# A change to a kernel

A Trainium2 kernel in raw Bass. Each change is traced through the code before it is run; then its result is given, and at the end why.

## The inputs

From the reference program:

~~~python
D_MODEL = 1024
BATCH = 1
SEQ = 256
DEPTH = 1
HEAD_DIM = 64
MIX_WIDTH = D_MODEL
FOX_WIDTH = MIX_WIDTH // 2
SB_WIDTH = MIX_WIDTH - FOX_WIDTH
N_FOX_HEADS = FOX_WIDTH // HEAD_DIM
N_SB_HEADS = SB_WIDTH // HEAD_DIM
IN_PROJ_WIDTH = 3 * FOX_WIDTH + 3 * SB_WIDTH + N_FOX_HEADS
Q_BLOCK = 128
N_MEM = 256
N_XATTN_HEADS = 4
XATTN_HEAD_DIM = D_MODEL // N_XATTN_HEADS
N_GROUPS = 4
EXPERTS_PER_GROUP = 4
N_EXPERTS = N_GROUPS * EXPERTS_PER_GROUP
TOP_K_IN_GROUP = 2
D_FF_EXPERT = D_MODEL // 4
EPS = 1e-6
DEPTH_2 = 2
GRID_W = 64
CTX_LEN = 256
F_GROUPS = 4
F_GROUP_DIM = D_MODEL // 16
F_WIDTH = F_GROUPS * F_GROUP_DIM
M_HEADS = 4
M_HEAD_DIM = 3 * D_MODEL // 32
M_WIDTH = M_HEADS * M_HEAD_DIM
M_CHUNK = 64
K_CONV = 5
A_HEADS = 4
A_NOPE = 64
A_ROPE = 32
A_V = 3 * D_MODEL // 32
A_WIDTH = A_HEADS * A_V
Q_LORA = D_MODEL // 4
KV_LORA = D_MODEL // 8
ROPE_THETA = 10000.0
MLP_HIDDEN = 4 * D_MODEL
MIX_WIDTH_2 = F_WIDTH + M_WIDTH + A_WIDTH
_drawn_inputs = setup_inputs
def setup_inputs(seed=0):
    out = dict(first_inputs(seed))
    for name, value in second_inputs(seed + 1).items():
        if name != "x":
            out[name + "_2"] = value
    return out
def setup_inputs(seed=0):
    import zlib
    import numpy as np
    out = dict(_drawn_inputs(seed))
    spreads = {}
    factors = {'norm_fox_out': 2.827,
     'norm_sb_out': 2.868,
     'norm_xattn': 8.0,
     'norm_mem': 8.0,
     'norm_ffn': 3.016,
     'b_router_group': 64.0,
     'b_router_expert': 6.702,
     'norm_final': 2.692,
     'g_norm1_2': 8.0,
     'g_norm2_2': 4.611,
     'g_mlstm_2': 27.814,
     'g_q_norm_2': 8.0,
     'g_kv_norm_2': 8.0}
    for name, (base, spread) in spreads.items():
        noise = np.random.default_rng([zlib.crc32(name.encode()), seed]).standard_normal(out[name].shape)
        drawn = base * np.exp(spread * noise) if base else spread * noise
        out[name] = __import__('jax').numpy.asarray(drawn.astype(out[name].dtype))
    for name, factor in factors.items():
        out[name] = (out[name] * factor).astype(out[name].dtype)
    return out
~~~

## The kernel

This version passes the check below. Parts that the changes do not touch are left out, as marked.

~~~python
from contextlib import ExitStack
import numpy as np
import concourse.bass as bass
from concourse import mybir
F32 = mybir.dt.float32
F32R = mybir.dt.float32r
ALU = mybir.AluOpType
ACT = mybir.ActivationFunctionType
AX_X = mybir.AxisListType.X
P = 128
D = 1024
KT = D // P
T = 256
TB = T // P
NF = 8
HD = 64
NX = 4
NE = 16
NL = 2
MH = 4
MD = 96
# ... lines 22 to 29 left out
CTX, LAT, ALL = slice(0, T), slice(T, 2 * T), slice(0, 2 * T)
# ... lines 31 to 54 left out
COL = {}
# ... lines 56 to 62 left out
N_LCOLS = 1408
# ... lines 64 to 69 left out
NORM, SQ_AT, ADD_AT, STEPS, HALVES = {}, {}, {}, {}, {}
_sq = _add = 0
for _i, (_name, _steps, _halves) in enumerate(NORM_LIST):
    NORM[_name], STEPS[_name], HALVES[_name] = _i, _steps, _halves
# ... lines 74 to 97 left out
def normed(name):
    if name in V_N:
        return "u_v", V_AT[name] + V_N[name]
    if name == "fin1":
        return "fin1_tile", KT
    return "norm_out", OUT_NORMS.index(name) + 1
# ... lines 104 to 122 left out
UNITS = [("fox", h, None) for h in range(NF)] + [("xat", h, None) for h in range(NX)]
for _l in range(NL):
    if _l == 0:
        UNITS += [(f"mctx{_l}", h, None) for h in range(MH)]
    UNITS += [(f"mlat{_l}", h, q) for h in range(MH) for q in range(TB)]
UNIT0 = {}
for _i, _u in enumerate(UNITS):
    UNIT0.setdefault(_u[0], _i)
class Jobs:
    def __init__(self):
        self.first, self.engines, self.counted = {}, [], []
    def add(self, phase, count, engine, counted=True):
# ... lines 135 to 137 left out
    def number(self, phase, j=0):
        return self.first[phase] + j
    def full(self, n):
        return self.counted[: n + 1].count(True)
    def emptied(self, n):
        engine = self.engines[n]
        if engine.startswith("mlstm"):
            return "ml_sum", MH * (int(engine[-1]) + 1)
        return f"job_emptied_{engine}", self.engines[: n + 1].count(engine)
JOBS = Jobs()
for _phase, _count, _engine in [("qk", 8, "act"), ("v", 4, "act"), ("xkv", 8, "act"), ("out1", 4, "dve"),
                                ("xq", 4, "act"), ("xo", 4, "dve")]:
    JOBS.add(_phase, _count, _engine)
JOBS.add("moe_y", 4, "dve", False)
for _l in range(NL):
    _w = 2 if _l == 0 else 1
    for _phase, _count, _engine in [("mqk", 8, "act"), ("mv", 4, "act"), ("mo", 4, "act"), ("cq", 2, "act"),
                                    ("ckv", 1, "act"), ("pf", 2, "act"), ("uq", 4, "act"), ("rot", 5, "dve"),
                                    ("kn", 4, "act"), ("va", 4, "act"),
                                    ("fa0", 2, "act"), ("fy0", 2, "act"), ("fa1", 2 * (_w - 1), "act"), ("fy1", 2 * (_w - 1), "act"),
# ... lines 158 to 164 stand in the diff
            if name not in sems:
                sems[name] = stack.enter_context(nc.semaphore(name))
            return sems[name]
        base = (nc.sbuf_base + 31) // 32 * 32
        top = [0]
        def at(name, shape, off, dtype=F32):
            n = int(np.prod(shape[1:]))
            return nc.alloc_sbuf_tensor_at(name, list(shape), dtype, offset=base + 4 * off)
# ... lines 173 to 177 left out
        lw = at("lw", [P, N_LCOLS], lw_at)
# ... lines 179 to 182 left out
        ul = at("ul", [P, KT, 2 * T], ul_at, F32R)
        uv = at("uv", [P, KT, 2 * T], ul_at)
        sq_at = take(5 * 512)
        sq = at("sq", [P, 5, 512], sq_at)
# ... lines 187 to 192 stand in the diff
        small = at("small", [P, 256], take(256))
        modv = at("modv", [P, 192], take(192))
        gmod = at("gmod", [P, 2 * NL, 16], take(64))
        macc = at("macc", [P, 2 * UNIT_TURN], take(16))
# ... lines 197 to 201 left out
        w0 = take(16464)
        assert base + 4 * top[0] <= nc.sbuf_top, (base + 4 * top[0], nc.sbuf_top)
        qk = at("qk", [P, 16, T], w0)
        v1 = at("v1", [P, TB, D], w0 + 4096)
        heads = at("heads", [P, KT, T], w0 + 6144)
        kx = at("kx", [P, KT, T], w0 + 8192)
        vx = at("vx", [P, TB, D], w0 + 10240)
        sbt = [at(f"sbt{i}", [P, 4, 512], w0 + 12288 + i * 2048) for i in range(2)]
        spent = at("spent", [P, 4, T], w0 + 12288)
        qx = at("qx", [P, KT, T], w0)
        gates = at("gates", [P, NE, T], w0)
        eg = at("eg", [P, 2, T], w0 + 4096)
        hidh = at("hidh", [P, 2, T], w0 + 4608, F32R)
        hidl = at("hidl", [P, 2, T], w0 + 5120, F32R)
        qkp = at("qkp", [MD, 8, TB, 260], w0)
        qa = at("qa", [MD, MH, 512], w0)
        ka = at("ka", [MD, MH, 512], w0 + 2048)
        ml = at("ml", [P, 8, 512], w0)
        qc = at("qc", [MD, 8, 512], w0 + 4160)
        mv = at("mv", [P, 4, MH, MD + 1], w0 + 8256)
        mo = at("mo", [MD, MH, 512], w0 + 9808)
        va = at("va", [P, 4, 384], w0 + 11856)
        yfh = at("yfh", [P, 2, 512], w0 + 11856, F32R)
        pf = at("pf", [P, 2, 512], w0 + 13392)
        yf = pf
        yfl = at("yfl", [P, 2, 512], w0 + 13392, F32R)
        cq = at("cq", [P, 2, 512], w0 + 14416)
# ... lines 229 to 234 stand in the diff
        prob = [sq[:, i, :] for i in range(2)]
        probT = [sq[:, 2 + i, :] for i in range(2)]
        fa = sq[:, 0:2, :].rearrange("p a (b c) -> p a b c", b=TB)
        rows = [rows_buf[32 * d:32 * d + MH] for d in range(2)]
        pair = [stack.enter_context(nc.psum_tensor(f"pair{i}", [P, 1024], F32)) for i in range(4)]
        bank = [pair[i // 2][:, 512 * (i % 2):512 * (i % 2) + 512] for i in range(8)]
        uh_f32 = at("uh_f32", [P, KT, 2 * T], uh_at)
        late_slot = [at("mod_w0", [P, 1024], lw_at), at("mod_w1", [P, 1024], sq_at + 2048)]
        late_c = at("mod_c", [P, 2, 1024], rows_at + 512)
        mod_w = [[uh_f32[:, 4 * k:4 * k + 4, CTX] for k in range(2)], [late_slot[k][:, :] for k in range(2)]]
        mod_c = [[uv[:, 4 * k:4 * k + 4, CTX] for k in range(2)], [late_c[:, k, :] for k in range(2)]]
        def tab(name, rows=P):
            a, n = COL[name]
            return table[0:rows, a:a + n]
        def ltab(name):
            a, n = LCOL[name]
            return lw[:, a:a + n]
        ident, ones = tab("ident"), tab("ones")
        row_ident = [ident[32 * d:32 * d + MH, 32 * d:32 * d + MH] for d in range(2)]
# ... lines 254 to 259 left out
            def link(self, ins):
                ins.then_inc(self.sem, 1)
                self.n += 1
                self.eng.wait_ge(self.sem, self.n if self.more is None else self.more + self.n)
# ... lines 264 to 268 left out
        def full(eng, phase, j=0):
            n = JOBS.number(phase, j)
            eng.wait_ge(S("job_full"), JOBS.full(n))
            return bank[n % 4]
        def emptied(ins, engine):
            ins.then_inc(S(f"job_emptied_{engine}"), 1)
        def wait_emptied(eng, phase, j):
            sem, count = JOBS.emptied(JOBS.number(phase, j))
# ... lines 277 to 279 left out
        def mlb(l, i):
            return JOBS.number(f"mlstm_{l}", i) % 4
        def ml_args(l, h, kb, d):
# ... lines 283 to 289 stand in the diff
        def _(sp):
            for t in range(4):
                sp.dma_start(res[:, 2 * t:2 * t + 2, LAT], x_in[:, 2 * t:2 * t + 2, :]).then_inc(S(f"x_in{t}"), 16)
            sp.dma_start(table[:, 0:N_EARLY], table_in[:, 0:N_EARLY]).then_inc(S("early_in"), 16)
            for s in range(RING):
                sp.dma_start(ring[:, s, :], w_stream[s]).then_inc(S(f"piece_in{s}"), 16)
            sp.dma_start(table[:, N_EARLY:], table_in[:, N_EARLY:]).then_inc(S("table_in"), 16)
            sp.dma_start(res[:, :, CTX], mem_in).then_inc(S("mem_in"), 16)
            sp.dma_start(lw[:, :], small_in[0]).then_inc(S("lw_in0"), 16)
            with sp.Fori(1, N_PIECES // RING) as i:
                for s in range(RING):
                    sp.wait_ge(S("w_lo"), i * RING + (s + 1 - RING))
                    sp.dma_start(ring[:, s, :], w_stream[i * RING + s]).then_inc(S(f"piece_in{s}"), 16)
            for s in range(N_PIECES % RING):
                n = N_PIECES // RING * RING + s
                sp.wait_ge(S("w_lo"), n + 1 - RING)
                sp.dma_start(ring[:, s, :], w_stream[n]).then_inc(S(f"piece_in{s}"), 16)
            sp.wait_ge(S("norm_out"), normed("fin2")[1])
# ... lines 308 to 310 left out
        def _(pool):
            pool.memset(spin[:, :].bitcast(F32), 1.0).then_inc(S("spin_set"), 1)
            pool.wait_ge(S("u_v"), normed("mem")[1])
            pool.dma_start(res[:, :, CTX], ctx_in).then_inc(S("ctx_in"), 16)
            pool.wait_ge(S("c_silu"), 1)
            pool.dma_start(c_rows, c_work[:, 0, :]).then_inc(S("c_out"), 16)
            pool.wait_ge(S("c_out"), 16)
            def mod_loads(l):
                c_all = c_rows.rearrange("(o r) k -> o (r k)", o=1)
                for k in range(2):
                    src = c_all[:, k * 1024:(k + 1) * 1024].to_broadcast([P, 1024])
# ... lines 322 to 324 left out
                for g in range(l * N_MOD, (l + 1) * N_MOD):
                    if g >= l * N_MOD + 2:
                        pool.wait_ge(S("mod_used"), g - 1)
                    src = mod_stream[g]
                    if l == 0:
                        src = src.rearrange("p (a b) -> p a b", a=4)
# ... lines 331 to 344 stand in the diff
                    pool.wait_ge(S("mod_used"), (l + 2) * N_MOD)
                    pool.dma_start(lw[:, :], small_in[l + 1]).then_inc(S(f"lw_in{l + 1}"), 16)
        @block.scalar
        def _(act):
            ch = Chain(act, "act_step")
            hi_at = [0]
            def hi_part(s, landed, used):
# ... lines 352 to 354 left out
                act.activation(wh[:, s, :], ring[:, s, :], ACT.Copy).then_inc(S("w_hi"), 1)
# ... lines 356 to 364 left out
            def square(name, t, src, p, n, after=True):
                if name.startswith("head"):
                    dst = sq[0:p, 4, 0:n]
                elif t == 0 and name not in LOOPED:
# ... lines 369 to 376 left out
            def root(name, p, n, width):
                i = NORM[name]
                act.wait_ge(S("norm_ms"), i + 1)
                if i:
                    sem, count = normed(NORM_LIST[i - 1][0])
                    act.wait_ge(S(sem), count)
                ch.link(act.activation(rstd[0:p, 0:n], norm_bank(name)[0:p, 0:n], ACT.Ln, bias=tab("eps")[0:p],
                                       scale=1.0 / width))
                act.activation(rstd[0:p, 0:n], rstd[0:p, 0:n], ACT.Exp, scale=-0.5).then_inc(S("norm_rstd"), 1)
# ... lines 386 to 410 left out
            def transposed(i):
# ... lines 412 to 414 left out
                act.activation(probT[i % 2], bank[6][:, :], ACT.Copy).then_inc(S("sm_pt"), 1)
            def log1p_rows(src, dst, sem_in, count, sem_out):
# ... lines 417 to 419 left out
                act.activation(dst, dst, ACT.Ln, bias=1.0).then_inc(S(sem_out), 1)
            act.preload_act_table_set("natural_log_exp_and_others")
            for t in range(4):
                act.wait_ge(S(f"x_in{t}"), 16)
# ... lines 424 to 428 left out
            act.activation(c_work[:, 0, :], tab("c16", 16), ACT.Exp, scale=-1.0).then_inc(S("c_exp"), 1)
            for s in range(8):
# ... lines 431 to 435 left out
                if s == 0:
                    act.wait_ge(S("mem_in"), 16)
# ... lines 438 to 458 left out
            for h in range(NF + 1):
                if h < NF:
# ... lines 461 to 466 left out
                    act.activation(t[:, 0, :], t[:, 0, :], ACT.Ln, bias=1.0).then_inc(S("sb_ln"), 1)
                if h >= 1:
                    g = h - 1
                    act.wait_ge(S("sb_arg"), g + 1)
                    act.activation(sbt[g % 2][:, 3, :], sbt[g % 2][:, 2, :], ACT.Exp).then_inc(S("sb_w"), 1)
# ... lines 472 to 508 left out
            act.activation(logit_rows[0:20, :], bank[6][0:20, 0:T], ACT.Identity,
                           bias=tab("b_route", 20)).then_inc(S("rt_rows"), 1)
# ... lines 511 to 515 left out
            act.activation(rt[:, :, 22:23], rt[:, :, 23:24], ACT.Exp).then_inc(S("rt_exp"), 1)
            for e in range(NE // 2):
                act.wait_ge(S("gate_full"), e + 1)
                act.activation(gates[:, 2 * e:2 * e + 2, :], bank[4 + e % 2][:, :].rearrange("p (a t) -> p a t", a=2),
                               ACT.Copy).then_inc(S("gate_in"), 1)
            split(S_MOE + 2)
            def moe_unit(i, k):
# ... lines 523 to 529 left out
                act.activation(hidh[:, a % 2, :], eg[:, a % 2, :], ACT.Copy).then_inc(S("moe_hi"), 1)
# ... lines 531 to 555 left out
            for l in range(NL):
# ... lines 557 to 559 left out
                if l == 0:
                    act.wait_ge(S("ctx_in"), 16)
# ... lines 562 to 588 left out
                for j in range(8):
                    cc = cols if j < 4 else ALL
                    act.wait_ge(S("conv_sum"), 8 * l + j + 1)
                    act.activation(qc[:, j, cc], qc[:, j, cc], ACT.Silu).then_inc(S("conv_done"), 1)
# ... lines 593 to 610 left out
                for d in range(2):
                    act.wait_ge(S("gcol_full"), 2 * l + d + 1)
                    act.activation(gcol[:, d, :, :], bank[4 + d][:, 0:16].rearrange("p (a b) -> p a b", a=4),
                                   ACT.Copy).then_inc(S("gcol_in"), 1)
# ... lines 615 to 641 left out
                for h in range(MH):
                    round_u(f"y_{l}", h, [(uh[0:MD, h, cols], ya[:, h, cols], None)],
                            ("sm_out", UNIT0[f"mlat{l}"] + TB * (h + 1)))
                for j in range(2):
                    round_u(f"y_{l}", MH + j, [(yfh[:, j, cols], yf[:, j, cols], None)],
                            JOBS.emptied(JOBS.number(f"fy1_{l}" if l == 0 else f"fy0_{l}", j)))
                def head_round(h):
                    round_u(f"y_{l}", MH + 2 + h, [(uh[0:MD, MH + h, cols], mo[:, h, cols], None)])
                def head_ln(h):
                    act.wait_ge(S("ml_v"), 4 * (l * MH + h + 1))
                    for d in range(2):
                        b = bank[mlb(l, 2 * (h % 2) + d)]
                        last = act.activation(den[d][:, cols], b[MD:MD + 1, cols], ACT.Abs)
                    ch.link(last)
                    for d in range(2):
                        act.activation(den[d][:, cols], den[d][:, cols], ACT.Ln,
                                       bias=table[MD:MD + 1, COL["tiny"][0]:COL["tiny"][0] + 1]).then_inc(S("ml_ln2"), 1)
                def head_exp(h):
                    for d in range(2):
                        act.wait_ge(S("ml_min"), 2 * (l * MH + h) + d + 1)
                        act.activation(den[d][:, cols], den[d][:, cols], ACT.Exp).then_inc(S("ml_rden"), 1)
                def head_square(h):
                    act.wait_ge(S("ml_sum"), l * MH + h + 1)
                    square(f"head_{l}_{h}", 0, quot[0][:, cols], MD, n)
                def exps(h, kb):
                    for d in range(2):
                        if kb >= 2 or l == 0:
                            act.wait_ge(S("ml_arg"), ml_args(l, h, kb, d))
                        if 4 * (l * MH + h) + kb >= 2:
                            act.wait_ge(S("ml_v"), 4 * (l * MH + h) + kb - 1)
                        bias = gcol[:, d, kb, h:h + 1]
                        e = sq[:, 2 * (kb % 2) + d, :]
# ... lines 674 to 707 stand in the diff
                for m in range(KT + lag):
                    if m < KT:
                        split(p0 + N_IN2 + min(m, KT - 2) + AHEAD)
                    if m >= lag:
# ... lines 712 to 714 left out
                root(f"n2_{l}", P, n, D)
                round_mod(l, 1)
                for half, name in enumerate("ab"):
                    pu = p0 + N_IN2 + N_OUT2 + half * 32
                    b0, f0 = JOBS.number(f"up{name}_{l}"), JOBS.full(JOBS.number(f"up{name}_{l}"))
                    h0 = (2 * l + half) * MC
                    split(pu + AHEAD - 1)
                    with act.Fori(0, MC // 4) as i:
                        for j in range(4):
                            split_turn(i, 4, pu, j + AHEAD, j + AHEAD)
                            act.wait_ge(S("job_full"), i * 4 + (f0 + j))
# ... lines 726 to 730 left out
                            act.wait_ge(S("job_emptied_act"),
                                        i * 4 + (JOBS.emptied(b0)[1] + j))
# ... lines 733 to 740 left out
                    else:
                        nxt = "n1_1" if l == 0 else "fin2"
                        turns = 4 if l < NL - 1 else 3
# ... lines 744 to 763 left out
        def _(pe):
            begun = []
            def mm(*operands, **flags):
                ins = pe.matmul(*operands, **flags)
                if begun:
                    begun.clear()
                    ins.then_inc(S("piece_used"), 1)
                return ins
            def claim(phase, j=0):
                n = JOBS.number(phase, j)
                if n >= 4:
                    sem, count = JOBS.emptied(n - 4)
                    pe.wait_ge(S(sem), count)
                return bank[n % 4]
# ... lines 778 to 794 left out
            def finish(ins):
                ins.then_inc(S("job_full"), 1)
# ... lines 797 to 799 left out
            def norm(name, p, n):
                before, after, spare = SPIN.get(name, (0, 0, 0))
                turn_over(before, spare)
                if STEPS[name] > 1:
                    end = ADD_AT[name] + STEPS[name] - (0 if name in LOOPED else 1)
                    pe.wait_ge(S("norm_add"), end)
                else:
                    pe.wait_ge(S("norm_sq"), SQ_AT[name] + 1)
                s = 4 if name.startswith("head") else 3
                for j in range(HALVES[name]):
                    last = mm(norm_bank(name)[0:p, 0:n], ones[0:p, 0:p], sq[0:p, s, j * n:(j + 1) * n],
                              start=(j == 0), stop=(j == HALVES[name] - 1))
                last.then_inc(S("norm_ms"), 1)
                turn_over(after, spare)
# ... lines 814 to 902 left out
            def weighted(i):
                kind, h, q = UNITS[i]
                pe.wait_ge(S("sm_pt"), i + 1)
                if i:
                    pe.wait_ge(S("sm_out"), i)
# ... lines 908 to 926 left out
            pe.wait_ge(S("table_in"), 16)
# ... lines 928 to 944 left out
            for h in range(NF + 2):
# ... lines 946 to 970 left out
                if h == 2:
                    pe.wait_ge(S("sm_out"), NF)
# ... lines 973 to 986 left out
            pe.wait_ge(S("norm_rstd"), NORM["fox"] + 1)
# ... lines 988 to 1053 left out
            for l in range(NL):
# ... lines 1055 to 1088 left out
                for d in range(2):
                    pe.wait_ge(S("ml_rows"), 2 * l + d + 1)
# ... lines 1091 to 1096 left out
                pe.wait_ge(S("norm_rstd"), NORM[f"cq_{l}"] + 1)
                norm(norm_ckv, P, 512)
                pe.wait_ge(S("norm_out"), normed(f"cq_{l}")[1])
# ... lines 1100 to 1113 left out
                pe.wait_ge(S("norm_out"), normed(f"ckv_{l}")[1])
                ukv = ltab("ukv")
                for h in range(MH):
                    b = claim(f"kn_{l}", h)
                    finish(mm(b[0:64, :], ukv[:, h * 64:(h + 1) * 64], ckv[:, :], start=True, stop=True))
                for j in range(4):
                    b = claim(f"va_{l}", j)
                    finish(mm(b[:, 0:384], ckv[:, j * P:(j + 1) * P], ukv[:, 256:640], start=True, stop=True))
                cn = tab("cn").rearrange("p (b n) -> p b n", b=2)
                sn = tab("sn").rearrange("p (b n) -> p b n", b=2)
                for s in range(n // T):
                    c0 = cols.start + s * T
                    for ft in range(2):
                        b = claim(f"fa{s}_{l}", ft)
                        wait_emptied(pe, f"pf_{l}", ft)
                        for nb in range(TB):
                            last = mm(b[:, nb * T:(nb + 1) * T], pf[:, ft, c0 + nb * P:c0 + (nb + 1) * P],
                                      tab("cdsd"), start=True, stop=True)
                        finish(last)
                    for ft in range(2):
                        b = claim(f"fy{s}_{l}", ft)
                        wait_emptied(pe, f"fa{s}_{l}", ft)
                        for nb in range(TB):
                            mm(b[:, 0:T], fa[:, ft, nb, 0:P], cn[:, nb, :], start=(nb == 0), stop=False)
                            last = mm(b[:, 0:T], fa[:, ft, nb, P:2 * P], sn[:, nb, :], start=False, stop=(nb == 1))
                        finish(last)
                pe.wait_ge(S("mla_keys"), l + 1)
                wait_emptied(pe, f"va_{l}", 3)
                units = range(UNIT0["mctx0"], UNIT0["mlat1"]) if l == 0 else range(UNIT0["mlat1"], len(UNITS))
                for i in range(units.start, units.stop + 2):
                    if i < units.stop:
                        scores(i)
                    if units.start < i <= units.stop:
                        transposes(i - 1)
                    if i >= units.start + 2:
# ... lines 1149 to 1162 stand in the diff
                        pe.wait_ge(S("ml_p"), kk - 1)
                    tc = cols if kb < 2 else LAT
                    mm(bank[4 + kb % 2][:, tc], qc[:, 4 + h, kb * P:(kb + 1) * P], qc[:, h, tc],
                       start=True, stop=True).then_inc(S("ml_s"), 1)
                def values(h, kb):
                    kk = 4 * (l * MH + h) + kb
                    pe.wait_ge(S("ml_p"), kk + 1)
                    tc = cols if kb < 2 else LAT
                    for d in range(2):
                        b = bank[mlb(l, 2 * (h % 2) + d)]
# ... lines 1173 to 1221 stand in the diff
                parts(s)
                pe.wait_ge(S("w_lo"), s + 2)
# ... lines 1224 to 1230 stand in the diff
                norm(f"head_{l}_{MH - 1}", MD, n)
                for m in range(2):
                    if m:
                        begun.append(s + m)
                    finish(output(early[m], m, KT - 1))
                for m in range(2, KT):
                    b = claim(f"out_{l}", m)
# ... lines 1238 to 1241 left out
                norm(f"n2_{l}", P, n)
                for half, name in enumerate("ab"):
                    pu = p0 + N_IN2 + N_OUT2 + half * 32
                    b0 = JOBS.number(f"up{name}_{l}")
                    e_dve, e_act = JOBS.emptied(b0 - 1)[1], JOBS.emptied(b0)[1]
                    if half == 0:
                        together(f"n2_{l}", pu, [(claim(f"upa_{l}", j)[:, 0:n], P, cols, True, "job_full")
                                                 for j in range(3)])
                        b = claim(f"upa_{l}", 3)
# ... lines 1251 to 1254 left out
                    with pe.Fori(1 if half == 0 else 0, MC // 4) as i:
                        for j in range(4):
# ... lines 1257 to 1262 left out
                            last.then_inc(S("job_full"), 1)
                    pd = pu + MC
                    b0 = JOBS.number(f"dn{name}_{l}")
# ... lines 1266 to 1268 left out
                    with pe.Fori(0, 4) as i:
                        for m in range(2):
# ... lines 1271 to 1279 left out
                            last.then_inc(S("job_full"), 1)
            norm("fin2", P, T)
        @block.vector
        def _(dve):
            ch = Chain(dve, "dve_step")
            tt, ts, stt = dve.tensor_tensor, dve.tensor_scalar, dve.scalar_tensor_tensor
            lo_at = [0]
            def lo_part(s, count):
                dve.wait_ge(S("w_hi"), count)
                tt(wl[:, s, :], ring[:, s, :], wh[:, s, :].bitcast(F32), ALU.subtract).then_inc(S("w_lo"), 1)
# ... lines 1290 to 1296 left out
            def add_square(name, t, p, n):
# ... lines 1298 to 1301 left out
                tt(sq[0:p, 3, 0:n], sq[0:p, 3, 0:n], sq[0:p, t % 2, 0:n], ALU.add).then_inc(S("norm_add"), 1)
# ... lines 1303 to 1313 left out
            def norm(name, steps):
                dve.wait_ge(S("norm_rstd"), NORM[name] + 1)
                done = []
                for i, (parts, lows) in enumerate(steps):
                    for o, src, g, r in parts:
                        last = stt(o, src, g, r, ALU.mult, ALU.mult)
                    last.then_inc(S("u_v"), 1)
                    done.append(lows)
                    if i >= 2:
                        rest(name, i - 2, done[i - 2])
                for i in range(max(0, len(done) - 2), len(done)):
                    rest(name, i, done[i])
                return last
# ... lines 1327 to 1351 left out
            def out_of(i):
# ... lines 1353 to 1364 left out
                last.then_inc(S("sm_out"), 1)
# ... lines 1366 to 1372 left out
            tt(cw, cv, tab("c16", 16), ALU.mult).then_inc(S("c_silu"), 1)
# ... lines 1374 to 1398 left out
            ts(crow[:, 0, :], bank[6][0:NF, 0:T], tab("b_forget", NF), None, ALU.add).then_inc(S("fox_f"), 1)
# ... lines 1400 to 1404 left out
            ts(crow[:, 4, :], crow[:, 3, :], -1.0, None, ALU.mult).then_inc(S("fox_c"), 1)
# ... lines 1406 to 1413 left out
            for h in range(NF + 2):
                if h < NF:
                    t = sbt[h % 2]
                    dve.wait_ge(S("sb_ln"), h + 1)
                    stt(t[:, 1, :], bank[4 + h % 2][:, :], 0.0, t[:, 0, :], ALU.max,
                        ALU.add).then_inc(S("sb_softplus"), 1)
                    dve.wait_ge(S("sb_softplus"), h + 1)
                    logs = t[:, 1, :].rearrange("p (k t) -> p k t", k=2)
                    stt(logs, m_ge[:, :, 0:T], 0.0, logs, ALU.is_ge, ALU.mult).then_inc(S("sb_log"), 1)
                if 1 <= h <= NF:
                    g = h - 1
                    dve.wait_ge(S("sb_t"), g + 1)
                    tt(sbt[g % 2][:, 2, :].rearrange("p (k t) -> p k t", k=2),
                       bank[6][:, :].rearrange("p (k t) -> p k t", k=2), m_ge[:, :, 0:T],
                       ALU.add).then_inc(S("sb_arg"), 1)
# ... lines 1429 to 1437 left out
                if h == 4:
                    dve.wait_ge(S("norm_rstd"), NORM["fox"] + 1)
                    g = tab("g_fox")
                    for j in range(4):
                        stt(uv[:, j, LAT], heads[:, j, :], g[:, j:j + 1], rstd[:, 0:T], ALU.mult,
                            ALU.mult).then_inc(S("u_v"), 1)
# ... lines 1444 to 1498 left out
            ts(nbest, best, -1.0, None, ALU.mult).then_inc(S("rt_max"), 1)
# ... lines 1500 to 1510 left out
            tt(diff, m2, m1, ALU.subtract).then_inc(S("rt_diff"), 1)
# ... lines 1512 to 1522 left out
            ts(hidl[:, 0, 0:P], ones, 0.0, None, ALU.mult).then_inc(S("moe_lo"), 1)
# ... lines 1524 to 1526 left out
            def moe_unit(i, k):
# ... lines 1528 to 1532 left out
                tt(e_a, e_a, gates[:, bass.ds(i * 2 + a // 2, 1), :].rearrange("p a t -> p (a t)"),
                   ALU.mult).then_inc(S("moe_eg"), 1)
# ... lines 1535 to 1537 left out
                tt(e_a, bank[6 + a % 2][:, 0:T], e_a, ALU.mult).then_inc(S("moe_v"), 1)
# ... lines 1539 to 1541 left out
                tt(hidl[:, a % 2, :], e_a, hidh[:, a % 2, :].bitcast(F32), ALU.subtract).then_inc(S("moe_lo"), 1)
# ... lines 1543 to 1588 left out
            dve.wait_ge(S("norm_rstd"), NORM["fin1"] + 1)
            g = tab("g_fin1")
            for j in range(KT):
                stt(res[:, j, LAT], res[:, j, LAT], g[:, j:j + 1], rstd[:, 0:T], ALU.mult,
                    ALU.mult).then_inc(S("fin1_tile"), 1)
# ... lines 1594 to 1611 left out
            for l in range(NL):
# ... lines 1613 to 1621 left out
                for d in range(2):
# ... lines 1623 to 1625 left out
                    ts(rows[d][:, 1, :], bank[4][rf, :], bg[rf, :], None, ALU.add).then_inc(S("ml_f"), 1)
# ... lines 1627 to 1631 left out
                def gate_rows(d):
# ... lines 1633 to 1649 left out
                    ts(rr[:, 3, :], rr[:, 3, :], -1.0, None, ALU.mult).then_inc(S("ml_rows"), 1)
# ... lines 1651 to 1673 left out
                dve.wait_ge(S("norm_rstd"), NORM[f"cq_{l}"] + 1)
                for j in range(2):
                    last = stt(cq[:, j, cols], cq[:, j, cols], g[:, j:j + 1], rstd[:, 0:n], ALU.mult, ALU.mult)
                last.then_inc(S("norm_out"), 1)
                dve.wait_ge(S("norm_rstd"), NORM[f"ckv_{l}"] + 1)
                stt(ckv[:, :], ckv[:, :], tab(f"g_kvn_{l}"), rstd[:, :], ALU.mult, ALU.mult).then_inc(S("norm_out"), 1)
                for h in range(MH + 1):
                    b = full(dve, f"rot_{l}", h)
                    o = qa[:, h, LAT] if h < MH else kr[:, LAT]
                    t1 = sq[0:MD, 2 + h // 2, (h % 2) * T:(h % 2 + 1) * T]
                    tt(t1, b[0:MD, 0:T], tab("sin", MD), ALU.mult)
                    ch.link(tt(o, o, tab("cos", MD), ALU.mult))
                    emptied(tt(o, o, t1, ALU.add), "dve")
                dve.wait_ge(S("job_emptied_dve"), JOBS.emptied(JOBS.number(f"rot_{l}", MH))[1])
# ... lines 1688 to 1690 left out
                units = range(UNIT0["mctx0"], UNIT0["mlat1"]) if l == 0 else range(UNIT0["mlat1"], len(UNITS))
# ... lines 1692 to 1697 left out
                dve.wait_ge(S("sm_out"), units.stop)
# ... lines 1699 to 1702 left out
                masks = [m_ge[:, :, 1:T + 1], tab("m_le").rearrange("p (k t) -> p k t", k=2)]
                gm = tab(f"g_ml_{l}", MD)
                def args(h, kb):
# ... lines 1706 to 1717 stand in the diff
                    dve.wait_ge(S("ml_s"), kk + 1)
                    for d in range(2):
                        e = sq[:, 2 * (kb % 2) + d, :]
                        dve.wait_ge(S("ml_e"), 2 * kk + d + 1)
                        last = stt(e[:, tc], bank[4 + kb % 2][:, tc], MD ** -0.5, e[:, tc], ALU.mult, ALU.mult)
                    last.then_inc(S("ml_p"), 1)
                def head_min(h):
# ... lines 1725 to 1737 stand in the diff
                def head_value(h):
                    dve.wait_ge(S("norm_rstd"), NORM[f"head_{l}_{h}"] + 1)
                    q = quot[0][:, cols]
                    stt(q, q, gm[:, h:h + 1], rstd[0:MD, 0:n], ALU.mult, ALU.mult).then_inc(S("norm_out"), 1)
                    dve.wait_ge(S("norm_out"), normed(f"head_{l}_{h}")[1])
                    tt(mo[:, h, cols], q, mo[:, h, cols], ALU.mult).then_inc(S("u_v"), 1)
# ... lines 1744 to 1769 stand in the diff
                    for which, cc in ((1, CTX), (0, LAT)):
                        if l and which:
                            continue
                        c = 2 * (l * 48 + 8 * chunk + m) + which
                        src = b[:, cc] if l == 0 else b[:, 0:T]
                        last = stt(res[:, m, cc], src, modv[:, c:c + 1], res[:, m, cc], ALU.mult, ALU.add)
                    return last
                for m in range(KT):
                    split(p0 + N_IN2 + min(m, KT - 2) + AHEAD)
                    b = full(dve, f"out_{l}", m)
# ... lines 1780 to 1789 left out
                for half, name in enumerate("ab"):
# ... lines 1791 to 1840 left out
                    def down_turn(i, fixed=None):
                        for j in range(2):
                            dve.wait_ge(S("job_full"), i * 2 + (f0 + j))
# ... lines 1844 to 1861 left out
                        if nxt:
                            for j in range(2):
                                dve.wait_ge(S("norm_sq"), i * 2 + (SQ_AT[nxt] + j + 1))
                                dve.wait_ge(S("norm_add"), i * 2 + (ADD_AT[nxt] + j))
                                tt(sq[:, 3, 0:n], sq[:, 3, 0:n], sq[:, j, 0:n], ALU.add).then_inc(S("norm_add"), 1)
# ... lines 1867 to 1878 left out
            dve.wait_ge(S("norm_rstd"), NORM["fin2"] + 1)
# ... lines 1880 to 1882 left out
            last.then_inc(S("norm_out"), 1)
def pack(inputs):
# ... lines 1885 to 1937 left out
    def put(name, a, rows=P):
# ... lines 1939 to 1988 left out
    small = np.zeros((NL, P, N_LCOLS), np.float32)
    bm = f["b_mod_2"].reshape(NL * 48, P).transpose(1, 0)
    put("b_mod", np.stack([bm, bm], 2))
    for l in range(NL):
        for k2 in (1, 2):
            g = cols_of(f[f"g_norm{k2}_2"][l])
            put(f"g{k2}_{l}", np.stack([g, g], 2))
# ... lines 1996 to 2009 left out
    return {"w_stream": stream, "mods": mods, "table": table, "small": small, "x": act_fm(f["x"]), "mem": act_fm(f["mem"]), "ctx": act_fm(f["ctx_2"])}
def kernel(**inputs):
    import concourse.bacc as bacc
    from concourse.bass_utils import run_bass_kernel_spmd
    arrays = pack(inputs)
    nc = bacc.Bacc("TRN2", target_bir_lowering=False, num_devices=1)
# ... lines 2016 to 2022 stand in the diff
~~~

## The check

Each version is built for the chip and then run in the instruction-level simulator with its race detector on. The run must end, and the outputs must be finite and agree with the reference within bounds. A version can fail by a data race, a semaphore race, a deadlock, NaN or inf, wrong values, a read of memory that it has not written, or a refusal by the build. The simulator fills memory that was never written with NaN and refuses most reads of bytes that still belong to an earlier tile.

## Change 1, to the kernel above

~~~diff
--- before.py
+++ after.py
@@ -158,7 +158,7 @@
                                     ("mlstm", 4, f"mlstm{_l}"),
                                     ("out", 8, "dve"), ("upa", MC, "act"), ("dna", 8, "dve"), ("upb", MC, "act"), ("dnb", 8, "dve")]:
         JOBS.add(f"{_phase}_{_l}", _count, _engine, _phase != "mlstm")
-def build(nc, w_stream, mod_stream, c_rows, table_in, small_in, x_in, mem_in, ctx_in, out):
+def build(nc, w_stream, mod_stream, c_rows, ml_dram, den_dram, table_in, small_in, x_in, mem_in, ctx_in, out):
     with ExitStack() as stack:
         sems = {}
         def S(name):
@@ -187,6 +187,7 @@
         rows_at = take(5 * 512)
         rows_buf = at("rows_buf", [32 + MH, 5, 512], rows_at)
         crow = at("crow", [NF, 5, T], rows_at)
+        mrow_at = at("mrow", [P, 4, 512], rows_at)
         logit_rows = at("logit_rows", [32, T], rows_at)
         c_work = at("c_work", [16, 2, P], rows_at + 1280)
         rstd = at("rstd", [P, 2 * T], take(2 * T))
@@ -229,6 +230,7 @@
         ckv = at("ckv", [P, 512], w0 + 15440)
         kr = at("kr", [MD, 512], w0 + 15952)
         ya = at("ya", [MD, MH, 512], w0 + 14416)
+        rb_late = at("rb_late", [P, 4, 512], w0 + 11856)
         hh = at("hh", [P, MC, 512], w0, F32R)
         hl = at("hl", [P, MC, 512], w0 + 8192, F32R)
         rt = small[:, 96:224].rearrange("p (b c) -> p b c", b=TB)
@@ -283,7 +285,9 @@
             if l == 0:
                 return 2 * (4 * h + kb) + d + 1
             return 2 * 4 * MH + 2 * (2 * h + kb - 2) + d + 1
-        rb, arg = [ml[:, d, :] for d in range(2)], [ml[:, 4 + d, :] for d in range(2)]
+        arg = [ml[:, 4 + d, :] for d in range(2)]
+        rb = [lw[:, 0:1024].rearrange("p (d t) -> p d t", d=2), ml[:, 0:2, :], rb_late[:, 0:2, :], rb_late[:, 2:4, :]]
+        mrow = mrow_at[MD:MD + 1]
         den, quot = [ml[MD:MD + 1, 2 + d, :] for d in range(2)], [ml[0:MD, 6 + d, :] for d in range(2)]
         block = stack.enter_context(nc.Block())
         @block.sync
@@ -331,14 +335,47 @@
                     pool.dma_start(mod_w[l][g % 2], src).then_inc(S(f"mod_in{g % 2}"), 16)
             pool.wait_ge(S("job_full"), JOBS.full(JOBS.number("xkv", 7)))
             mod_loads(0)
+            def row_load(l, h):
+                pool.dma_start(rb[h], ml_dram[l, :, h, 0, :].rearrange("(o d) t -> o d t", o=1).to_broadcast([P, 2, 512])
+                               ).then_inc(S(f"rb_in{h}"), 16)
+            def max_load(l, h):
+                if h >= 2:
+                    pool.wait_ge(S("ml_min"), 2 * (l * MH + h - 1))
+                k = 2 * (h % 2)
+                pool.dma_start(mrow[:, k:k + 2, :], ml_dram[l, :, h, 1, :].rearrange("(o d) t -> o d t", o=1)
+                               ).then_inc(S(f"max_in{h % 2}"), 16)
             for l in range(NL):
                 cols = lin_cols(l)
+                for d in range(2):
+                    pool.wait_ge(S("ml_rows"), 2 * l + d + 1)
+                    pool.dma_start(ml_dram[l, d], rows[d][:, 3:5, :]).then_inc(S("rows_out"), 16)
+                pool.wait_ge(S("rows_out"), 32 * (l + 1))
+                pool.wait_ge(S("job_full"), JOBS.full(JOBS.number(f"va_{l}", 3)))
+                row_load(l, 0)
+                for h in range(2):
+                    max_load(l, h)
+                pool.wait_ge(S("sm_out"), UNIT0["mlat1"] if l == 0 else len(UNITS))
+                pool.wait_ge(S("conv_done"), 8 * l + 8)
+                row_load(l, 1)
                 for j in range(2):
                     pool.wait_ge(S("u_l"), U_AT[f"y_{l}"] + MH + j + 1)
                     for q in range(4):
                         for dst, src in ((uh, yfh), (ul, yfl)):
                             pool.tensor_copy(dst[MD:P, 4 * j + q, cols],
                                              src[32 * q:32 * q + 32, j, cols]).then_inc(S("y_moved"), 1)
+                pool.wait_ge(S("y_moved"), 16 * (l + 1))
+                for h in range(2, MH):
+                    row_load(l, h)
+                for h in range(MH):
+                    pool.wait_ge(S("ml_rden"), 2 * (l * MH + h) + 2)
+                    out = den_dram[l, h].rearrange("(o d) t -> o d t", o=1)
+                    pool.dma_start(out, ml[MD:MD + 1, 2:4, :]).then_inc(S("den_out"), 16)
+                    pool.wait_ge(S("den_out"), 16 * (l * MH + h + 1))
+                    if h:
+                        pool.wait_ge(S("norm_out"), normed(f"head_{l}_{h - 1}")[1])
+                    pool.dma_start(ml[0:MD, 6:8, :], out.to_broadcast([MD, 2, 512])).then_inc(S("quot_in"), 16)
+                    if h + 2 < MH:
+                        max_load(l, h + 2)
                 if l + 1 < NL:
                     pool.wait_ge(S("job_full"), JOBS.full(JOBS.number(f"out_{l}", 0)))
                     mod_loads(l + 1)
@@ -674,34 +711,29 @@
                         if kb < 2:
                             if l == 0:
                                 act.activation(e[:, CTX], arg[d][:, CTX], ACT.Exp, bias=bias)
-                            last = act.activation(e[:, LAT], rb[d][:, LAT], ACT.Exp, bias=bias)
+                            last = act.activation(e[:, LAT], rb[h][:, d, LAT], ACT.Exp, bias=bias)
                         else:
                             last = act.activation(e[:, LAT], arg[d][:, LAT], ACT.Exp, bias=bias)
                         last.then_inc(S("ml_e"), 1)
-                for h in range(MH):
-                    for d in range(2):
-                        c = 2 * (l * MH + h) + d + 1
-                        act.wait_ge(S("ml_b"), c)
-                        act.activation(rb[d][:, cols], bank[6][:, cols], ACT.Copy).then_inc(S("ml_b_in"), 1)
-                    act.wait_ge(S("ml_b_in"), c)
-                    exps(h, 0)
+                for h in range(MH + 1):
+                    if h < MH:
+                        act.wait_ge(S(f"rb_in{h}"), 16 * (l + 1))
+                        exps(h, 0)
+                    if h >= 2:
+                        root(f"head_{l}_{h - 2}", MD, n, MD)
                     if h:
                         head_ln(h - 1)
+                    if h < MH:
+                        exps(h, 1)
                     if h >= 2:
                         head_round(h - 2)
-                    exps(h, 1)
                     if h:
                         head_exp(h - 1)
-                    exps(h, 2)
+                    if h < MH:
+                        exps(h, 2)
+                        exps(h, 3)
                     if h:
                         head_square(h - 1)
-                    exps(h, 3)
-                    if h:
-                        root(f"head_{l}_{h - 1}", MD, n, MD)
-                head_ln(MH - 1)
-                head_round(MH - 2)
-                head_exp(MH - 1)
-                head_square(MH - 1)
                 root(f"head_{l}_{MH - 1}", MD, n, MD)
                 head_round(MH - 1)
                 lag = l
@@ -1149,14 +1181,6 @@
                         weighted(i - 2)
                 pe.wait_ge(S("sm_out"), units.stop)
                 pe.wait_ge(S("conv_done"), 8 * l + 8)
-                def spread(h, d):
-                    g = l * MH + h
-                    if d:
-                        pe.wait_ge(S("ml_b_in"), 2 * g + 1)
-                    elif g >= 2:
-                        pe.wait_ge(S("ml_sum"), g - 1)
-                    mm(bank[6][:, cols], row_ident[d][:, h:h + 1].to_broadcast([MH, P]), rows[d][:, 3, cols],
-                       start=True, stop=True).then_inc(S("ml_b"), 1)
                 def keys(h, kb):
                     kk = 4 * (l * MH + h) + kb
                     if kk >= 2:
@@ -1173,49 +1197,30 @@
                         last = mm(b[0:MD + 1, tc], mv[:, kb, h, :], sq[:, 2 * (kb % 2) + d, tc],
                                   start=(kb == 0), stop=(kb == 3), skip_group_check=True)
                     last.then_inc(S("ml_v"), 1)
-                def head_m(h):
-                    g = l * MH + h
-                    if g:
-                        pe.wait_ge(S("norm_rstd"), NORM[f"head_{l}_{h - 1}"] + 1 if h else NORM[f"n1_{l}"] + 1)
-                    pe.wait_ge(S("ml_b_in"), 2 * min(g + 2, (l + 1) * MH))
-                    for d in range(2):
-                        mm(bank[7 - d][MD:MD + 1, cols], row_ident[d][:, h:h + 1], rows[d][:, 4, cols],
-                           start=True, stop=True).then_inc(S("ml_m"), 1)
-                def head_spread(h):
-                    for d in range(2):
-                        pe.wait_ge(S("ml_rden"), 2 * (l * MH + h) + d + 1)
-                        mm(bank[7 - d][0:MD, cols], ones[MD:MD + 1, 0:MD], den[d][:, cols],
-                           start=True, stop=True).then_inc(S("ml_bc"), 1)
-                for h in range(MH):
-                    spread(h, 0)
-                    keys(h, 0)
-                    spread(h, 1)
+                for h in range(MH + 1):
+                    if h < MH:
+                        keys(h, 0)
                     if h:
                         values(h - 1, 3)
-                    keys(h, 1)
-                    if h:
-                        head_m(h - 1)
+                    if h >= 2:
+                        norm(f"head_{l}_{h - 2}", MD, n)
+                    if h < MH:
+                        keys(h, 1)
                         if h >= 2:
                             pe.wait_ge(S("ml_sum"), l * MH + h - 1)
-                    else:
-                        for j in range(4):
-                            claim(f"mlstm_{l}", j)
-                    values(h, 0)
-                    keys(h, 2)
-                    if h:
-                        head_spread(h - 1)
-                    values(h, 1)
-                    if h:
-                        norm(f"head_{l}_{h - 1}", MD, n)
-                    keys(h, 3)
-                    values(h, 2)
-                values(MH - 1, 3)
+                        elif h == 0:
+                            for j in range(4):
+                                claim(f"mlstm_{l}", j)
+                        values(h, 0)
+                        keys(h, 2)
+                        values(h, 1)
+                        keys(h, 3)
+                        values(h, 2)
                 s = p0 + N_IN2
                 def output(b, m, k):
                     if m < 2:
                         pe.wait_ge(S("u_l"), U_AT[f"y_{l}"] + (k + 1 if k < MH else k + 3))
                     return prod(b[:, 0:n], s + m, k, uh[:, k, cols], ul[:, k, cols], k == 0, k == KT - 1)
-                head_m(MH - 1)
                 pe.wait_ge(S("ml_sum"), l * MH + MH - 1)
                 pe.wait_ge(S("y_moved"), 16 * (l + 1))
                 early = [bank[JOBS.number(f"out_{l}", m) % 4] for m in range(2)]
@@ -1224,7 +1229,6 @@
                 for k in range(4):
                     for m in range(2):
                         output(early[m], m, k)
-                head_spread(MH - 1)
                 for k in range(4, KT - 1):
                     for m in range(2):
                         output(early[m], m, k)
@@ -1706,12 +1710,12 @@
                     if kb < 2 and l:
                         return
                     for d in range(2):
-                        if kb == 0:
-                            dve.wait_ge(S("ml_b_in"), 2 * (l * MH + h) + d + 1)
+                        if kb in (0, 2):
+                            dve.wait_ge(S(f"rb_in{h}"), 16 * (l + 1))
                         if kb:
                             dve.wait_ge(S("ml_e"), 2 * (4 * (l * MH + h) + kb - 1) + d + 1)
                         tc = CTX if kb < 2 else LAT
-                        tt(arg[d][:, tc], rb[d][:, tc], masks[d][:, kb % 2, :], ALU.add).then_inc(S("ml_arg"), 1)
+                        tt(arg[d][:, tc], rb[h][:, d, tc], masks[d][:, kb % 2, :], ALU.add).then_inc(S("ml_arg"), 1)
                 def weigh(h, kb):
                     kk = 4 * (l * MH + h) + kb
                     tc = cols if kb < 2 else LAT
@@ -1725,13 +1729,12 @@
                     for d in range(2):
                         c = 2 * (l * MH + h) + d + 1
                         dve.wait_ge(S("ml_ln2"), c)
-                        dve.wait_ge(S("ml_m"), c)
-                        stt(den[d][:, cols], den[d][:, cols], -1.0, bank[7 - d][MD:MD + 1, cols], ALU.mult,
+                        dve.wait_ge(S(f"max_in{h % 2}"), 32 * l + 16 * (h // 2 + 1))
+                        stt(den[d][:, cols], den[d][:, cols], -1.0, mrow[:, 2 * (h % 2) + d, cols], ALU.mult,
                             ALU.min).then_inc(S("ml_min"), 1)
                 def head_sum(h):
+                    dve.wait_ge(S("quot_in"), 16 * (l * MH + h + 1))
                     for d in range(2):
-                        dve.wait_ge(S("ml_bc"), 2 * (l * MH + h) + d + 1)
-                        ch.link(dve.tensor_copy(quot[d][:, cols], bank[7 - d][0:MD, cols]))
                         last = tt(quot[d][:, cols], bank[mlb(l, 2 * (h % 2) + d)][0:MD, cols], quot[d][:, cols], ALU.mult)
                     ch.link(last)
                     tt(quot[0][:, cols], quot[0][:, cols], quot[1][:, cols], ALU.add).then_inc(S("ml_sum"), 1)
@@ -1744,26 +1747,28 @@
                 def head_rest(h):
                     rest(f"y_{l}", MH + 2 + h,
                          [(ul[0:MD, MH + h, cols], mo[:, h, cols], uh[0:MD, MH + h, cols], None)])
-                for h in range(MH):
-                    args(h, 0)
-                    weigh(h, 0)
-                    args(h, 1)
+                for h in range(MH + 1):
+                    if h < MH:
+                        args(h, 0)
+                        weigh(h, 0)
+                    if h >= 2:
+                        head_value(h - 2)
+                    if h < MH:
+                        args(h, 1)
                     if h:
                         head_min(h - 1)
-                    weigh(h, 1)
-                    args(h, 2)
+                    if h < MH:
+                        weigh(h, 1)
+                        args(h, 2)
+                        weigh(h, 2)
+                    if h >= 2:
+                        head_rest(h - 2)
+                    if h < MH:
+                        args(h, 3)
                     if h:
                         head_sum(h - 1)
-                    if h >= 2:
-                        head_rest(h - 2)
-                    weigh(h, 2)
-                    args(h, 3)
-                    weigh(h, 3)
-                    if h:
-                        head_value(h - 1)
-                head_min(MH - 1)
-                head_rest(MH - 2)
-                head_sum(MH - 1)
+                    if h < MH:
+                        weigh(h, 3)
                 head_value(MH - 1)
                 head_rest(MH - 1)
                 def gated(l, m, b, chunk):
@@ -2016,7 +2021,9 @@
     args = [nc.dram_tensor(f"in_{n}", a.shape, F32, kind="ExternalInput").ap() for n, a in arrays.items()]
     out = nc.dram_tensor("out_dram", (P, KT, T), F32, kind="ExternalOutput").ap()
     c_rows = nc.dram_tensor("c_rows", (16, P), F32).ap()
-    build(nc, args[0], args[1], c_rows, *args[2:], out)
+    ml_dram = nc.dram_tensor("ml_dram", (NL, 2, MH, 2, 512), F32).ap()
+    den_dram = nc.dram_tensor("den_dram", (NL, MH, 2, 512), F32).ap()
+    build(nc, args[0], args[1], c_rows, ml_dram, den_dram, *args[2:], out)
     r = run_bass_kernel_spmd(nc, [{f"in_{n}": a for n, a in arrays.items()}], core_ids=[0])
     got = r.results[0]["out_dram"]
     return np.ascontiguousarray(got.transpose(2, 1, 0).reshape(1, T, D))
~~~

### Trace

1. The hunks, in order.
- `build` gains `ml_dram` and `den_dram`.
- `mrow_at` is [P,4,512] at `rows_at`, used only at partition 96.
- `rb_late` is [P,4,512] at w0+11856.
- `rb` becomes four per-head buffers: `lw[:, 0:1024]`, `ml[:, 0:2]` and the two halves of `rb_late`.
- Pool gains row stores, row/max loads and a den-to-quot bounce, with semaphores `rows_out`, `rb_in0..3`, `max_in0/1`, `den_out`, `quot_in`.
- ACT loses its bank 6 copies and runs `range(MH + 1)`, with `root` for head h-2.
- PE loses `spread`, `head_m` and `head_spread`; the head norms move one turn later.
- DVE reads `rb[h]` and `mrow`, waits `quot_in`, and is reordered.
- The host declares two DRAM tensors, (2,2,4,2,512) and (2,4,2,512).

2. Shapes. `ml_dram[l, d]` is [4,2,512], as is `rows[d][:, 3:5, :]`. `ml_dram[l, :, h, 0, :]` is [2,512], broadcast to [128,2,512]. The den store is [1,2,512] to [1,2,512]; the return is [96,2,512]. Every new DMA touches only DRAM and SBUF. `mrow` and `den` both start at partition 96, so the `stt` of `head_min` has both SBUF inputs in one quadrant.

3. Are rows 3 and 4 complete at the store? `ml_rows` is on the negation of row 3, and Pool waits 2l+d+1. Where row 4 is written is left out. The two stores share `rows_out`, but the wait is 32(l+1), the full sum, so neither can be missing. The Trainium skill's DMA page says that only the full count proves that the data landed, and the reads follow that wait. In layer 1 the CTX columns hold old finite bytes (layer 0 rows or `late_c`) and nobody uses them.

4. `rb[0]` over `lw`. Its readers are `ltab` weights. 256x384 for uq gives 768 columns and ukv gives 640, together 1408 = `N_LCOLS`; the table of names itself is left out. The load waits `job_full` for va 3, the last ukv matmul; matmuls complete in program order. The next writer is `mod_loads(1)`, after out_0 job 0 is full. That job needs `u_l` of head 3, so every `rb` read is over.

5. `rb[1]` is w0..w0+1024, over `qkp` and `qa`. The load waits `sm_out` = units.stop and `conv_done` = 8l+8, which covers both. `rb_late` is w0+11856..13904, over `va`, `yfh` and the first half of `pf/yf/yfl`. Its loads wait `y_moved` = 16(l+1): 2 x 4 x 2 copies per layer, all done. `mo` ends at 11856 and `ya` starts at 14416, so neither overlaps.

6. `mrow` is words 0..2047 of partition 96, while `rows_buf` stops at partition 35. `late_c` covers words 512..2559 on all partitions, but only after out_0 job 0, when all four `head_min` of layer 0 are done; Pool then waits `mod_used` before layer 1. Slot reuse: h=2 waits `ml_min` 2(4l+1), head 0's pair; h=3 waits 2(4l+2), head 1's pair. `max_in0` goes 16, 32, then 48, 64; DVE waits 32l+16(h//2+1), giving the same numbers, with one load in flight per semaphore.

7. Does the quot load overwrite bytes still being read? Pool waits `norm_out` of head h-1, which comes from the first `stt` of `head_value`. The following `tt(mo[:, h, cols], q, mo[:, h, cols], ALU.mult)` still reads `quot[0]`. That wait alone would leave a race. Pool also waited `ml_rden` = 2(4l+h)+2. That comes from `head_exp(h)`, which waited `ml_min` of head h, and DVE issues `head_min(h)` in turn h+1 after `head_value(h-1)`. The skill's TensorE page calls the DVE queue strict FIFO, and the printed code puts one increment on the last of several vector ops to cover all of them (`norm`, `weigh`). For h=3, turn 4 holds `head_value(2)` then `head_min(3)`. The read is behind the increment, so the race closes.

8. `den` reuse. `head_ln(h)` writes `den` in ACT turn h+1. ACT turn h ended with `head_square(h-1)`, waiting `ml_sum`; DVE had waited `quot_in` there, and Pool issued that load only after `den_out` 16(4l+h). The store's read is finished. `quot_in` itself has one load in flight, since `head_sum(h-1)` precedes `head_min(h)`.

9. ACT without `ml_b`: can `exps(0, 0)` and `exps(0, 1)` in layer 1 overwrite `prob` or `probT` early? There is no `ml_arg` wait for kb<2 there, and the `ml_v` waits (15, 16) are met by layer 0. `rb_in0` may also be early. But ACT earlier ran `round_u` with `("sm_out", UNIT0[f"mlat{l}"] + TB * (h + 1))`; h=3 gives the last unit, so all weighted matmuls have read `probT`. In layer 0, `ml_arg` comes after DVE's own `sm_out` wait. `gcol` was written by ACT long before that `sm_out` wait.

10. `arg`: `args(h, 0)` has no `ml_e` wait, yet `weigh(h-1, 3)` before it waited for that head's last exponentials. `args(h, 2)` waits `rb_in{h}` too, which gives layer 1 a direct wait, because kb 0 returns early.

11. Deadlock, turn 0: `keys(0,0)`, `args(0,0)`, `exps(0,0)`, `weigh(0,0)`; then kb 1, `values(0,0)`, kb 2 and kb 3 each wait on earlier pieces. Turn 2: `weigh(1,3)` came after `head_sum(0)`, fed by `head_exp(0)` in turn 1 before `exps(1,2)`. `values(1,3)` then goes, and `norm(head_0)` has its square from the end of ACT turn 1. `root(0)` follows `exps(2,0)`, whose `ml_v` needs `values(1,2)`. `head_value(0)` follows; `head_round(0)` follows `exps(2,1)`; `head_min(1)` needs `head_ln(1)`, issued before it. `head_rest(0)` precedes `args(2,3)`, and ACT issues `head_round(0)` before `exps(2,3)`. `head_sum(1)` needs Pool, which needs `norm_out` of head 0, already set. No cycle.

12. Turn 4: PE does `values(3,3)`, `norm(head_2)`, then waits `ml_sum` 4l+3. DVE reaches `head_sum(2)` in turn 3. The early output banks are those of heads 0 and 2, free by that count. k=6 needs `head_rest(2)`, after `head_min(3)`, whose `head_ln(3)` needs only `values(3,3)`. Then `head_square(3)`, `norm(head_3)` and `root(3)`. Nothing waits in a circle.

13. PSUM and `sq[4]`. Banks 6 and 7 lose all removed writes. `norm(head_{h-2})` waits the square that ACT made after `root(head_{h-3})`, so the norm bank was read. `square` of head h-1 comes after `root(head_{h-2})` in the same turn, so PE has read `sq[4]`. `values(h, 0)` still waits `ml_sum` for head h-2. The spin settings of the head norms are left out.

14. Arithmetic: DVE used `rows` 3 via bank 6, `rows` 4 via bank 7-d and ones x `den`. The DMAs deliver the same numbers under index 0, index 1 and `den`, with direction d kept at each step.

15. Weighing. No fault was found. The riskiest new access is the quot load over `quot[0]`, closed by `ml_rden` behind `head_min(h)`. Left over are unseen lines: those of `gate_rows` before its last, the names in `lw`, and the spin settings. The forecast is a pass.

Verdict before the run: it passes the check (chance of passing: 82 in 100).

### Result

The version read memory that it had not written, or went out of bounds.

~~~text
RuntimeError: Attempt to read data for sbuf tensor ml_87 (id: 44) accessed memory that's potentially conflicting with
  - hh_100 (line 172, 
~~~

## Trying a fix

The message refuses a read of `ml_87` because its bytes may belong to `hh_100`. Line 172 is where `at` allocates `hh`; the rest is cut. `hh` and `ml` both start at `w0`. Layer 0's MLP fills `hh`. In layer 1, `head_ln` and `head_exp` write `den` only over `cols`, likely `LAT`. The added store reads rows 2 and 3 of `ml` over all 512 columns, so at partition 96 words 1024..1279 and 1536..1791 are still `hh` bytes. The old matmul read `den[d][:, cols]`.

The store must read only `cols`. The return load needs the same cut, since `den_dram[1, h]` would otherwise hold unwritten words. Cutting both keeps the bounce; filling `den` would add writes. The rows store stays: row 3 is negated over its full width, and row 4 likely is full too, as that store runs before this one.

~~~diff
--- before.py
+++ after.py
@@ -369,10 +369,11 @@
                 for h in range(MH):
                     pool.wait_ge(S("ml_rden"), 2 * (l * MH + h) + 2)
-                    out = den_dram[l, h].rearrange("(o d) t -> o d t", o=1)
-                    pool.dma_start(out, ml[MD:MD + 1, 2:4, :]).then_inc(S("den_out"), 16)
+                    out = den_dram[l, h].rearrange("(o d) t -> o d t", o=1)[:, :, cols]
+                    pool.dma_start(out, ml[MD:MD + 1, 2:4, cols]).then_inc(S("den_out"), 16)
                     pool.wait_ge(S("den_out"), 16 * (l * MH + h + 1))
                     if h:
                         pool.wait_ge(S("norm_out"), normed(f"head_{l}_{h - 1}")[1])
-                    pool.dma_start(ml[0:MD, 6:8, :], out.to_broadcast([MD, 2, 512])).then_inc(S("quot_in"), 16)
+                    pool.dma_start(ml[0:MD, 6:8, cols],
+                                   out.to_broadcast([MD, 2, cols.stop - cols.start])).then_inc(S("quot_in"), 16)
                     if h + 2 < MH:
                         max_load(l, h + 2)
~~~

In layer 1 both DMAs now cover just the columns that ACT wrote and DVE reads. In layer 0 they are likely unchanged at 512. The shapes agree, [1, 2, n] out and [MD, 2, n] back, and every semaphore count stays. The risk is a fault that the stop hid late in layer 1, such as a race around `quot` or the early output banks. The traced waits cover these, so a pass is likely. Chance of passing: 80 in 100.

The patched version passed the check.

The run confirms that narrowing both DMAs removes the refused read; it was not run on a chip. The two cuts were not tested apart. The patch cures the fault: the store no longer touches the words that layer 1 left alone. It adds no wait and gives up no part of the change. That row 4 is full and that `cols` is `LAT` in layer 1 were guesses at left-out lines, though the unchanged rows store passed.

## Why change 1 failed

The deciding rule is the checker's: it refuses most reads of bytes under one name while they belong to another tensor, whether or not the value is used later. Before the change the `den` rows were read only through `den[d][:, cols]`, the same slice that ACT wrote, so the other half was never touched.

Only the checker objects: the stale words would travel to the `CTX` half of `quot`, while the printed DVE and ACT uses in layer 1 take `cols`. Chip: not run.

The trace in hindsight. Step 2 recorded "The den store is [1,2,512] to [1,2,512]" and compared the shapes only with each other. Step 8 tested the order of the `den` reuse but not its columns. Setting `den[d][:, cols]` beside `ml[MD:MD + 1, 2:4, :]` for l = 1, with `hh` at the same w0, shows the fault before the run.

Step 3 was unsound in kind. It called layer 1's `CTX` row columns "old finite bytes (layer 0 rows or `late_c`)" that "nobody uses", although the store itself is a read, and bytes of `late_c` would draw this same objection. The patched version keeps that row store and passes, so under this rule those columns were written again as rows in layer 1, and step 3's account of them was false. The printed `ts(rr[:, 3, :], ...)` agrees with that for row 3 if `rr` keeps the whole rows; how `rr` is formed and who writes row 4 are left out. Step 15 then ranked the quot load as riskiest for its ordering, although the faulty read was the den store just before it.

To carry over. When a DMA replaces column-sliced engine operands on a buffer shared by several names, compare its full column range with what was written under that name in every layer, since carrying unused stale columns is still a read to the checker.
